# Adaptive-norm trunk block mixing RWKV, retention and mLSTM heads, with feed-forward

A Trainium2 kernel in Tile, and a series of changes to it. Each change is traced through the code, then its result is given.

The kernel works through the sequence in blocks of 512 tokens, keeps features on the 128 partitions, and spills intermediates such as `sp_rw`, `sp_mix` and `sp_x1` to DRAM tiles. Generator lanes yield lists of matmuls, and the `Sched` object collects the operations of every engine and emits them by lane and block priority. For RWKV, `rwkv_p` builds the masked products `ATA` and `ATB` and the raw blocks `Nt`, `rwkv_i` completes the triangular inverse `XF`, and `rwkv_c` carries the state `St` through four chunks of 64 tokens. PSUM is split by tag into four `dn`, two `mx`, one `ch` and one `ml` tile of 512 fp32 columns, one bank each. Waits between engines and the reuse of slots follow from the recorded reads and writes of each tile.

## The inputs

The reference program's inputs, by name, type and shape:

~~~text
x: float32 [1, 2048, 1024]
c: float32 [1, 1024]
ada_w: float32 [1, 1024, 6144]
ada_b: float32 [1, 6144]
norm_mix: float32 [1, 1024]
norm_ffn: float32 [1, 1024]
w_in: float32 [1, 1024, 3976]
mix_gn: float32 [1, 1024]
rwkv_mu: float32 [1, 1408]
rwkv_w0: float32 [1, 384]
rwkv_w2: float32 [1, 64, 384]
rwkv_a0: float32 [1, 384]
rwkv_a2: float32 [1, 64, 384]
rwkv_g2: float32 [1, 128, 384]
rwkv_k_k: float32 [1, 384]
rwkv_k_a: float32 [1, 384]
rwkv_r_k: float32 [1, 6, 64]
mlstm_conv_w: float32 [1, 4, 768]
mlstm_conv_b: float32 [1, 768]
mlstm_i_b: float32 [1, 4]
mlstm_f_b: float32 [1, 4]
w_out: float32 [1, 1024, 1024]
ffn_w_in: float32 [1, 1024, 5632]
ffn_w_out: float32 [1, 2816, 1024]
final_norm: float32 [1024]
~~~

## The kernel

This version passes the check below. Parts that the changes do not touch are left out, as marked.

~~~python
import math
from contextlib import ExitStack
import numpy as np
import concourse.bass as bass
import concourse.tile as tile
from concourse import mybir
from concourse._compat import with_exitstack
F32 = mybir.dt.float32
F32R = mybir.dt.float32r
AF = mybir.ActivationFunctionType
ALU = mybir.AluOpType
AX = mybir.AxisListType
P = 128
D = 1024
KT = 8
T = 512
TT = T // P
W = 256
NW = T // W
CH = 64
NCH = W // CH
DFF = 2816
NFF = DFF // P
FG = 4
EPS_RMS = 1e-6
EPS_GN = 1e-5
KEEP = ("wout", "wfi", "wfo")
KAP = 0.5 * math.exp(-0.5)
PCOL_SPEC = [
# ... lines 30 to 33 left out
PCOL = {}
# ... lines 35 to 38 left out
NPC = _o
CONST_SPEC = [
# ... lines 41 to 43 left out
CONST = {}
# ... lines 45 to 48 left out
NCO = _o
FF_GROUPS = [(0,4),(4,2),(6,4),(10,4),(14,4),(18,4)]
CFG = dict(w=4, raw=4, big=9, g=4, x=8, tmp=5, per=2, vd=1, nt=2, inv=1, xi=1, pr=1, x2=1, ld=2, wg=2, t1=4, gb=4, base=1, mt=2, mc=8,
           cv=1, mb=1, r1=4, dn=4, mx=2, ch=1, ml=1, bc=2, s2=1, hold=1.5, margin=0.16, warm=18, ahead=2, sm=1, a1=2, wm=0, wc=0.4, fa=True, ff=True, fh=True, pes=True, nw=5, ws=2, fp=(0, 3, 6))
PRIO = dict(W=99, U=-20, A=-8, G=2, F=3, C=-7.5, P=-5, M=-4.9, S=-4)
PRIO_PE = dict(W=99, U=-20, A=0, G=10, F=11, C=-5, P=-4.9, M=-4.8, S=-6)
class Sched:
    ENG = ("pe", "dve", "act", "pool", "dma")
    def __init__(self, prio, margin):
        self.ops = []
        self.stage = ("A", 0)
        self.prio = prio
        self.margin = margin
        self.flags = set()
        self.hist = {}
        self.bufs = {}
        self.psum = set()
        self.changes = 0
    def tile(self, pool, shape, dt, tag, bufs, name):
        t = pool.tile(shape, dt, tag=tag, name=name, bufs=bufs)
        self.hist.setdefault(tag, []).append(t.tensor.name)
        self.bufs[tag] = bufs
        if tag in ("dn", "mx", "ch", "ml"):
            self.psum.add(t.tensor.name)
        return t
# ... lines 74 to 96 left out
    def ports(self, eng, fn, aps):
        if eng == "pool":
            return True
        if eng != "dve":
            return False
        src = [x for x in aps[1:] if x.free_size() > 1 and x.tensor.name not in self.psum]
        if len(src) > 1:
            return True
        return fn in ("copy", "scalar") and len(src) == 1 and aps[0].tensor.name not in self.psum
    @staticmethod
    def mode(aps):
        up = lambda v: 32 if v <= 32 else 64 if v <= 64 else 128
        k, m = up(aps[1].partition_size()), up(aps[1].free_size())
        return (k, 128 if k == 128 and m == 32 else m)
    LAT = {
# ... lines 112 to 152 left out
    def emit(self):
# ... lines 154 to 157 left out
        def edge(i, j):
            succ[i].append(j)
            left[j] += 1
# ... lines 161 to 188 left out
        def key(j, e):
            op = self.ops[j]
            lane, blk = op[1]
            if e == "dve" and len(op[2]) > 1:
                return 90.0, j
            return self.prio[e == "pe"][lane] + 10.0 * blk, j
        def met(i, r, slot=False):
            if slot and self.ops[i][0] == "dma" and r:
                r += 1.1
            ready[i] = max(ready[i], r)
            left[i] -= 1
            if not left[i]:
                for e in self.ops[i][2]:
                    heapq.heappush(soon[e], (ready[i], i))
        def grant(tag):
            while free[tag] and queue[tag]:
                met(touch[queue[tag].pop()][0], heapq.heappop(free[tag]), True)
# ... lines 206 to 216 left out
        def wakes():
            return min(ready[x] for x in tiled) + CFG["hold"]
# ... lines 219 to 302 left out
def trunk(ctx: ExitStack, tc: tile.TileContext, a: dict):
    nc = tc.nc
    K = CFG
    S = a["xT"].shape[1]
    NB = S // T
    PSUM = bass.MemoryType.PSUM
    DRAM = bass.MemoryType.DRAM
    cp = ctx.enter_context(tc.tile_pool(name="cp", bufs=1))
    wp = ctx.enter_context(tc.tile_pool(name="wp", bufs=K["w"]))
    bp = ctx.enter_context(tc.tile_pool(name="bp", bufs=K["big"]))
    gp = ctx.enter_context(tc.tile_pool(name="gp", bufs=K["g"]))
    xp = ctx.enter_context(tc.tile_pool(name="xp", bufs=K["x"]))
    tp = ctx.enter_context(tc.tile_pool(name="tp", bufs=K["tmp"]))
    rp = ctx.enter_context(tc.tile_pool(name="rp", bufs=2))
    mp_ = ctx.enter_context(tc.tile_pool(name="mp", bufs=1))
    ms = ctx.enter_context(tc.tile_pool(name="ms", bufs=2))
    pd = ctx.enter_context(tc.tile_pool(name="pd", bufs=K["dn"], space=PSUM))
    px = ctx.enter_context(tc.tile_pool(name="px", bufs=K["mx"], space=PSUM))
    pc = ctx.enter_context(tc.tile_pool(name="pc", bufs=K["ch"], space=PSUM))
    pl = ctx.enter_context(tc.tile_pool(name="pl", bufs=K["ml"], space=PSUM))
    dr = ctx.enter_context(tc.tile_pool(name="dr", bufs=1, space=DRAM))
    L = Sched((PRIO, PRIO_PE), K["margin"])
# ... lines 325 to 344 left out
    tr_ = L.wrap("pe", nc.tensor.transpose, "tr")
    def mmi(out, l, r, start, stop):
        return mm_, (out, l, r), dict(start=start, stop=stop)
    def tri(out, src, idn):
        return tr_, (out, src, idn), {}
    uid = [0]
    def nm(s):
        uid[0] += 1
        return f"{s}_{uid[0]}"
    def dps():
        return L.tile(pd, [P, 512], F32, "dn", K["dn"], nm("dn"))
    def xps():
        return L.tile(px, [P, 512], F32, "mx", K["mx"], nm("mx"))
    def cps():
        return L.tile(pc, [P, 512], F32, "ch", K["ch"], nm("ch"))
    def lps():
        return L.tile(pl, [P, 512], F32, "ml", K["ml"], nm("ml"))
    def tmp():
        return L.tile(tp, [P, 512], F32, "tmp", K["tmp"], nm("tmp"))
    def R2(tag, bufs):
        return L.tile(rp, [P, 512], F32, tag, bufs, nm(tag))
    def R1(tag, bufs):
        return L.tile(rp, [P, 256], F32, tag, bufs, nm(tag))
    def M2():
        return L.tile(mp_, [P, 512], F32, "mt", K["mt"], nm("mt"))
    def M1():
        return L.tile(mp_, [P, 256], F32, "r1", K["r1"], nm("r1"))
    def small(n, tag):
        return L.tile(ms, [P, n], F32, tag, 2, nm(tag))
    n0 = CONST["bones1"][1]
    const = cp.tile([P, n0], F32, name="const")
    dma(const, a["const"][:, 0:n0])
    const2 = cp.tile([P, NCO - n0], F32, name="const2")
    pcol = cp.tile([P, NPC], F32, name="pcol")
    dma(pcol, a["pcol"])
    cond = L.tile(bp, [P, D], F32, "big", K["big"], nm("cond"))
    dma(cond, a["c"].to_broadcast([P, D]))
    def C(name, lo=0, n=None):
        s, e = CONST[name]
        if s < n0:
            return const[:, s + lo:(e if n is None else s + lo + n)]
        return const2[:, s - n0 + lo:(e if n is None else s + lo + n) - n0]
    def pcs(name, j=0, n=1):
        s, _ = PCOL[name]
        return pcol[:, s + j:s + j + n]
    ident = C("ident", 0, P)
    ones = C("ones")
    der = cp.tile([P, 64], F32, name="der")
    DER = {}
    dpos = [0]
    def derive(name, n):
        s = dpos[0]
        dpos[0] += n
        DER[name] = der[:, s:s + n]
        return DER[name]
# ... lines 400 to 407 left out
    mhalf = cp.tile([P, 8], F32, name="mhalf")
    nc.vector.memset(mhalf, -0.5)
    bones = cp.tile([P, P], F32R, name="bones")
    acopy(bones, C("bones1"))
    lwa = cp.tile([P, 2, 384], F32R, name="lwa")
    lg2 = cp.tile([P, 2, 384], F32R, name="lg2")
    gb = cp.tile([P, 8], F32, name="gb")
# ... lines 415 to 418 left out
    def ada(j, m, pool, tag, bufs, out):
        w = L.tile(pool, [P, D], F32, tag, bufs, nm("adaw"))
        dma(w, a["adaT"][j * D + m * P:j * D + (m + 1) * P, :])
        stt(w, w, 0.5, cond, ALU.mult, ALU.mult, accum_out=out)
    mod = [cp.tile([P, KT], F32, name=f"mod{j}") for j in range(2, 6)]
    g_m, sh_f, sc_f, g_f = mod
    modm = [cp.tile([P, 2], F32, name=f"modm{k}") for k in range(KT)]
    g1f = cp.tile([P, KT], F32, name="g1f")
    def gsh_m(k):
        return modm[k][:, 1:2], modm[k][:, 0:1]
    def ada_late():
        yield wait("start")
        for j in (2, 3, 4, 5):
            for m in range(KT):
                ada(j, m, gp, "g", K["g"], mod[j - 2][:, m:m + 1])
            tt(mod[j - 2], mod[j - 2], pcs("ada_b", j * 8, 8), ALU.add)
            yield []
        stt(g1f, sc_f, 1.0, pcs("norm_ffn", 0, 8), ALU.add, ALU.mult)
        L.flags.add("ada")
    def warm():
        ps = lps()
        for _ in range(K["warm"]):
            yield [(mmw, (ps[:, 0:P], ident, ident), dict(start=True, stop=True))]
    def wait(*names):
        return lambda: all(n in L.flags for n in names)
# ... lines 444 to 446 left out
    def split_in(src, n, parts, key, keep):
# ... lines 448 to 455 left out
        raw = L.tile(wp, [P, 512], F32, "wraw", K["raw"], nm("wraw"))
        dma(raw[:, 0:n], src)
        if keep:
            saved[key] = dr.tile([P, 2, n], F32, name=nm("wsave"))
# ... lines 460 to 482 left out
    def wcol(w, k):
        if isinstance(w[0], list):
            n = KT // len(w[0])
            k, i = k % n, k // n
            return w[0][i][:, k * P:(k + 1) * P], w[1][i][:, k * P:(k + 1) * P]
        t, c = w[k // 4], slice((k % 4) * P, (k % 4 + 1) * P)
        return t[:, 0, c], t[:, 1, c]
    def wsrc(name, i):
        src = a[name][i]
        return src if len(src.shape) == 2 else flat(src)
    def wpiece(src, n, key, keep):
        t = L.tile(wp, [P, 2, 512], F32R, "w", K["w"], nm("w"))
        split_in(src, n, [(t[:, :, 0:n], None, 0, n)], key, keep)
        return t
    def wslot(name, i):
        src = wsrc(name, i)
        return [wpiece(src[:, h * 512:h * 512 + 512], 512, (name, i, h), name in KEEP) for h in range(2)]
    def mm3(ps, whi, wlo, xhi, xlo, first, last):
        return [mmi(ps, whi, xhi, first, False), mmi(ps, whi, xlo, False, False), mmi(ps, wlo, xhi, False, last)]
    class Sumsq:
        def __init__(self, n=T):
            self.acc = None
            self.n = n
            self.pss = []
        def add(self, xt, fast=False, own=False):
            if self.acc is None:
                self.acc = L.tile(tp, [P, 512], F32, "acc", K["bc"], nm("acc"))[:, 0:self.n]
                act(self.acc, xt, AF.Square)
            else:
                sq = xt if own else tmp()[:, 0:self.n]
                act(sq, xt, AF.Square)
                (tt if fast else ett)(self.acc, self.acc, sq, ALU.add)
        def adds(self, xs):
            self.acc = L.tile(tp, [P, 512], F32, "acc", K["bc"], nm("acc"))[:, 0:self.n]
            self.pss = [dps() for _ in range(self.n // P)]
            for k, xt in enumerate(xs):
                sq = tmp()[:, 0:self.n]
                act(sq, xt, AF.Square)
                yield [mmi(ps[:, 0:1], sq[:, i * P:(i + 1) * P], ones[:, 0:1], k == 0, k == KT - 1)
                       for i, ps in enumerate(self.pss)]
        def fin(self, extra=None, far=False):
            n = self.n // P
            st = small(TT, "rst")
            rs = small(TT, "rrs")
            if self.pss:
                for i, ps in enumerate(self.pss):
                    ts(st[:, i:i + 1], ps[:, 0:1], 1.0 / D, EPS_RMS, ALU.mult, ALU.add)
            elif extra is None:
# ... lines 531 to 534 left out
            else:
                ps = dps()
                yield [mmi(ps[:, i:i + 1], s_[:, i * P:(i + 1) * P], ones[:, 0:1], s_ is self.acc, s_ is extra)
                       for i in range(n) for s_ in (self.acc, extra)]
                sums_ = ps[:, 0:n]
            if not self.pss:
                ts(st[:, 0:n], sums_, 1.0 / D, EPS_RMS, ALU.mult, ALU.add)
            gtt(rs[:, 0:n], st[:, 0:n], mhalf[:, 0:n], ALU.pow)
            dg = self.acc
            if far:
                ps = dps()
                yield [tri(ps[0:n, 0:P], rs[:, 0:n], ident)]
                acopy(dg[0:n, 0:P], ps[0:n, 0:P])
                row = dr.tile([n, P], F32, name=nm("row"))
                dma(row, dg[0:n, 0:P])
                dma(dg.rearrange("p (i t) -> p i t", t=P), row[None, :, :].to_broadcast([P, n, P]))
                return dg
            ps = dps()
            yield [mmi(ps[:, i * P:(i + 1) * P], rs[:, i:i + 1].to_broadcast([P, P]), ident, True, True) for i in range(n)]
            if extra is not None:
                return ps[:, 0:self.n]
            acopy(dg, ps[:, 0:self.n])
            return dg
    def split_mod(xt, bc, g, sh, own=False):
        t = xt if own else tmp()
        stt(t, xt, g, bc, ALU.mult, ALU.mult)
        h = L.tile(bp, [P, 2, T], F32R, "big", K["big"], nm("h"))
        act(h[:, 0, :], t, AF.Identity, bias=sh)
        stt(h[:, 1, :], t, sh, h[:, 0, :].bitcast(F32), ALU.add, ALU.subtract)
        return h
    def xload(b, k):
        xt = L.tile(xp, [P, T], F32, "x", K["x"], nm("x"))
        dma(xt, a["xT"][k * P:(k + 1) * P, b * T:(b + 1) * T])
        return xt
    def xtmp(b, k):
        t = tmp()
        dma(t, a["xT"][k * P:(k + 1) * P, b * T:(b + 1) * T])
        return t
    def rows_a(b, out):
        q = Sumsq()
        for k in range(KT):
            q.add(xtmp(b, k), own=True)
            yield []
        out.append((yield from q.fin(far=CFG['fa'])))
    def prep_a(b, bc):
        return [split_mod(xtmp(b, k), bc, *gsh_m(k), own=True) for k in range(KT)]
    carry = cp.tile([P, 11], F32, name="carry")
# ... lines 582 to 591 left out
    def step():
        while hooks:
            try:
                r = next(hooks[0])
            except StopIteration:
                hooks.pop(0)
                continue
            if r:
                yield r
            return
    def flush():
        while hooks:
            yield from step()
    def flat(q):
        return q.rearrange("p k c -> p (k c)")
    def col_tiles(srcs, hT, use, pair=True):
        n = 0
        if pair and len(srcs) > 1:
            sl = [wslot(*q) for q in srcs[0:2]]
            pss = [dps(), dps()]
            for k0 in (0, 4):
                for w, ps in zip(sl, pss):
                    for k in range(k0, k0 + 4):
                        yield mm3(ps, *wcol(w, k), hT[k][:, 0, :], hT[k][:, 1, :], k == 0, k == KT - 1)
            nxt = wslot(*srcs[2]) if len(srcs) > 2 else None
            for i in range(2):
                use(i, pss[i])
                yield from step()
            n = 2
# ... lines 621 to 631 left out
    def g1_rwkv(b, hT, done=()):
        sp_rw[b] = [dr.tile([P, T], F32, name=nm("sprw")) for _ in range(9)]
        sp_lo[b] = [dr.tile([2, P, T], F32, name=nm("splo")) for _ in range(2)]
        order = [9, 10, 0, 3, 6, 1, 4, 7, 2, 5, 8]
        def use(i, ps):
# ... lines 637 to 643 left out
            if b < NB - 1:
                vcopy(carry[:, j:j + 1], ps[:, T - 1:T])
            if j == 9:
                act(t[0:64, :], t[0:64, :], AF.Tanh)
# ... lines 648 to 652 left out
            else:
                lo = L.tile(tp, [P, T], F32R, "tmp", K["tmp"], nm("lo"))
                hi = L.tile(tp, [P, T], F32R, "tmp", K["tmp"], nm("hi"))
                acopy(hi, t)
                ett(lo, t, hi.bitcast(F32), ALU.subtract)
                dma(sp_lo[b][j - 9][0], hi.bitcast(F32))
                dma(sp_lo[b][j - 9][1], lo.bitcast(F32))
            if i % 3 == 1 and i > 1:
                L.flags.add(f"r{b}.{(i - 4) // 3}")
        for i, ps in enumerate(done):
            use(i, ps)
        n = len(done)
        yield from col_tiles([("winA", j) for j in order[n:]], hT, lambda i, ps: use(i + n, ps), pair=not n)
    def g1_rest(b, hT):
        sp_qk[b] = dr.tile([768, T], F32, name=nm("spqk"))
        sp_ret[b] = dr.tile([4, P, T], F32, name=nm("spret"))
        sp_o[b] = dr.tile([3, P, T], F32, name=nm("spo"))
        sp_g[b] = dr.tile([2, P, T], F32, name=nm("spg"))
        sp_v[b] = dr.tile([T, 640], F32, name=nm("spv"))
        gsb[b] = L.tile(ms, [P, TT, 8], F32, "gsb", 3, nm("gsb"))
        order = [11 + j for j in range(6)] + [20 + j for j in range(4)] + [17 + j for j in range(3)] + [24, 25]
        def use(i, ps):
            t = tmp()
            if i < 6:
                acopy(t, ps)
                dma(sp_qk[b][i * P:(i + 1) * P, :], t)
            elif i < 10:
                acopy(t, ps)
                dma(sp_ret[b][i - 6], t)
            elif i < 13:
# ... lines 683 to 689 left out
        def load(q):
            half, k = slots[q]
            return wpiece(a["winB"][half, :, k, :], 324, ("winB", half, k), "winB" in KEEP)
        ahead = [load(0), load(1)]
        for q, (half, k) in enumerate(slots):
            if k == 0:
                pss = [dps() for _ in range(TT)]
            w = ahead.pop(0)
            if q + 2 < len(slots):
                ahead.append(load(q + 2))
            wh, wl = w[:, 0, 0:324], w[:, 1, 0:324]
            for i in range(TT):
                o = pss[i][:, 0:324]
                xh = hT[k][:, 0, i * P:(i + 1) * P]
                xl = hT[k][:, 1, i * P:(i + 1) * P]
                yield [mmi(o, xh, wh, k == 0, False), mmi(o, xl, wh, False, False),
                       mmi(o, xh, wl, False, k == KT - 1)]
                if k == KT - 1:
                    t = tmp()
                    acopy(t[:, 0:324], pss[i][:, 0:324])
                    n = 324 if half == 0 else 316
                    dma(sp_v[b][i * P:(i + 1) * P, half * 324:half * 324 + n], t[:, 0:n])
                    if half == 1:
                        gcopy(gsb[b][:, i, :], t[:, 316:324])
            if k % 3 == 2 or k == KT - 1:
                yield from step()
        yield from col_tiles([("winA", j) for j in order], hT, use, pair=False)
        L.flags.add(f"t{b}")
    rS = [cp.tile([P, P], F32, name=f"rS{p}") for p in range(3)]
    rSd = [cp.tile([P, P], F32, name=f"rSd{p}") for p in range(3)]
    nbuf = [dr.tile([16, 32, 32], F32, name=f"nbuf{i}") for i in range(2)]
    xbuf = [dr.tile([8, 65, 64], F32, name=f"xbuf{i}") for i in range(2)]
    def setup_late():
        dma(const2, a["const"][:, n0:])
        for w, n in ((lwa, "lora_wa"), (lg2, "lora_g2")):
            t = tmp()
            dma(t[:, 0:384], a[n])
            acopy(w[:, 0, :], t[:, 0:384])
            ett(w[:, 1, :], t[:, 0:384], w[:, 0, :].bitcast(F32), ALU.subtract)
        dma(gb, a["gate_b"])
# ... lines 730 to 735 left out
    def diag(t, u):
        v = t.rearrange("g r c -> (g r c)").rearrange("(q x) -> q x", x=65 * 32)
        return v[:, u * 1024:u * 1024 + 1024].rearrange("q (o r t) -> q o r t", o=8, t=64)[:, :, :, 0:32]
    rk_count = [0]
    def rwkv_shared(b, w):
        out = []
        for i in range(2):
            t = L.tile(rp, [P, 2, W], F32R, "wg", K["wg"], nm("wg"))
            dma(t.bitcast(F32), sp_lo[b][i][:, :, w * W:(w + 1) * W].rearrange("u p t -> p u t"))
            out.append(t)
        return out
    def pairs(v):
        return v.rearrange("p (q e t) -> p q e t", e=2, t=CH)
    def sums(out, v):
        t = L.tile(rp, [P, 2, W], F32R, "s2", K["s2"], nm("s2"))
        acopy(t[:, 0, :], v)
        ett(t[:, 1, :], v, t[:, 0, :].bitcast(F32), ALU.subtract)
        return [mmi(out, bones, t[:, i, :], i == 0, i == 1) for i in range(2)]
    def rwkv_p(b, w, p, wal, gl):
        sl = slice(w * W, (w + 1) * W)
        kw = R1("ld", K["ld"])
        dma(kw, sp_rw[b][3 + p][:, sl])
# ... lines 758 to 764 left out
        L2 = xps()
        cs_ = slice(p * P, (p + 1) * P)
        yield [x for o, wt, v, rows in ((L1[:, 0:W], lwa, wal, slice(0, 64)), (L2[:, 0:W], lwa, wal, slice(64, 128)),
                                        (L2[:, W:2 * W], lg2, gl, slice(0, 128)))
               for x in mm3(o, wt[rows, 0, cs_], wt[rows, 1, cs_], v[rows, 0, :], v[rows, 1, :], True, True)]
        tw = R1("t1", K["t1"])
# ... lines 771 to 778 left out
        gt = R1("gb", K["gb"])
        acopy(gt, L2[:, W:2 * W])
        gts(tw, tw, 1.0, None, ALU.add)
        cum = R1("t1", K["t1"])
# ... lines 783 to 785 left out
        d3 = d.rearrange("p (c t) -> p c t", t=CH)
        tt(d3, c3, c3[:, :, 31:32].to_broadcast([P, NCH, CH]), ALU.subtract)
        dfac = L.tile(ms, [P, NCH + 1], F32, "dfac", 3, nm("dfac"))
        gtt(dfac[:, 0:NCH - 1], d3[:, 0:NCH - 1, CH - 1], c3[:, 1:NCH, 31], ALU.add)
        gcopy(dfac[:, NCH - 1:NCH], d3[:, NCH - 1, CH - 1:CH])
        gcopy(dfac[:, NCH:NCH + 1], c3[:, 0, 31:32])
        act(dfac, dfac, AF.Exp, scale=-KAP)
        e1 = L.tile(rp, [P, NCH, CH + 1], F32, "e1x", 1, nm("e1x"))
# ... lines 794 to 800 left out
        def qe(v):
            return v.rearrange("p (q e) t -> p q e t", e=2)
        AR = R2("AR", K["per"])
        AR4 = AR.rearrange("p (q x t) -> p q x t", x=4, t=CH)
        AR = AR.rearrange("p (c t) -> p c t", t=P)
        for e in range(2):
            stt(AR4[:, :, 3 * e, :], k3[:, e:NCH:2, :], DER["nkk"][:, p:p + 1], e1[:, e:NCH:2, 0:CH], ALU.mult, ALU.mult)
        gtt(AR4[:, :, 1:3, :], qe(r3), qe(e1[:, :, 1:CH + 1]), ALU.mult)
        BK = R2("BK", 1)
        BK4 = BK.rearrange("p (q x t) -> p q x t", x=4, t=CH)
        BK = BK.rearrange("p (c t) -> p c t", t=P)
# ... lines 812 to 814 left out
        for e in range(2):
            stt(BK4[:, :, 3 * e, :], b1.rearrange("p (c t) -> p c t", t=CH)[:, e:NCH:2, :], DER["kkh"][:, p:p + 1],
                rec.rearrange("p (c t) -> p c t", t=CH)[:, e:NCH:2, :], ALU.mult, ALU.mult)
        ts(ta, ta, DER["kah"][:, p:p + 1], DER["kac"][:, p:p + 1], ALU.mult, ALU.add)
        k2 = ta
# ... lines 820 to 830 left out
        pB = psB.rearrange("p (c t) -> p c t", t=P)
        yield [mmi(q[:, c, :], BK[h * 64:h * 64 + 64, c, :], AR[h * 64:h * 64 + 64, c, :], True, True)
               for c in range(NCH) for h, q in enumerate((pA, pB))]
        Nt = R1("Nt", K["nt"])
        N4 = Nt.rearrange("p (q h t) -> p q h t", h=2, t=CH)
        for e in range(2):
            es = slice(e * 64, e * 64 + 64)
            for h, ps_ in enumerate((psA, psB)):
                acopy(N4[es, :, h, :], ps_.rearrange("p (q x t) -> p q x t", x=4, t=CH)[es, :, 3 * e, :])
        mAT = C("maskAT")[:, None, :].to_broadcast([P, NCH // 2, 2 * P])
        ATs = []
        for ps_, tg in ((psA, "ATA"), (psB, "ATB")):
            t = R2(tg, K["per"])
            tt(t.rearrange("p (q y) -> p q y", q=NCH // 2), ps_.rearrange("p (q y) -> p q y", q=NCH // 2), mAT, ALU.mult)
            ATs.append(t.rearrange("p (c t) -> p c t", t=P))
        ATA, ATB = ATs
        pbt = xps()
        pvt = xps()
        yield [tri(pbt[:, c * P:(c + 1) * P], BK[:, c, :], ident) for c in range(NCH)] + [
            tri(pvt[:, q * P:(q + 1) * P], vs[:, q * P:(q + 1) * P], ident) for q in range(NCH // 2)]
        BKt = R2("BKt", K["per"])
        acopy(BKt, pbt)
        BKt = BKt.rearrange("p (c j) -> p c j", j=P)
        UV = R2("UV", K["per"])
        acopy(UV.rearrange("p (q e i) -> p q e i", e=2, i=P),
              pvt[:, 0:W].rearrange("p (q i) -> p q i", i=P)[:, :, None, :].to_broadcast([P, NCH // 2, 2, P]))
        UV = UV.rearrange("p (c i) -> p c i", i=P)
        nb = nbuf[rk_count[0] % 2]
# ... lines 859 to 861 left out
        for e in range(2):
            for u in range(2):
                r0 = e * 64 + u * 32
                dma(nb5[e, u], Nt.rearrange("p (g v t) -> p g v t", g=4, v=2)[r0:r0 + 32, :, u, :])
        blk = L.tile(rp, [P, 32, 32], F32, "base", K["base"], nm("base"))
        dma(blk, nb[:, None, :, :].to_broadcast([16, 8, 32, 32]))
        gset(blk.rearrange("p s t -> p (s t)")[:, 0:1024:33], 1.0)
        xi = L.tile(rp, [P, 4, 32], F32, "xi", K["xi"], nm("xi"))
        gcopy(xi, C("xinit").rearrange("p (c t) -> p c t", t=32))
        pr = R1("pr", K["pr"])
        for u in range(2):
            lo = u * 16
            n = 2 + 2 * u
            for t in range(1, 16):
                pv = pr[:, 0:n * (t + 1)].rearrange("p (c s) -> p c s", c=n)
                tt(pv, blk[:, lo:lo + t + 1, lo + t][:, None, :].to_broadcast([P, n, t + 1]), xi[:, 0:n, lo:lo + t + 1], ALU.mult)
                reduce(xi[:, 0:n, lo + t], pv, AX.X, ALU.add)
            if u == 0:
                pv = pr[:, 0:256].rearrange("p (t s) -> p t s", s=16)
                for c in range(2):
                    tt(pv, blk[:, 0:16, 16:32].rearrange("p s t -> p t s"), xi[:, c, None, 0:16].to_broadcast([P, 16, 16]), ALU.mult)
                    reduce(xi[:, c, 16:32], pv, AX.X, ALU.add)
        for u in range(2):
            dma(diag(xb_, u), xi[:, 2 * u:2 * u + 2, :])
        return dict(b=b, w=w, p=p, AR=AR, ATA=ATA, ATB=ATB, BKt=BKt, UV=UV, Nt=Nt, xb=xb_, dfac=dfac, bonus=bonus, gt=gt)
    def rwkv_i(c_):
        Nt, xb_ = c_["Nt"], c_["xb"]
        ATA, ATB, UV = c_["ATA"], c_["ATB"], c_["UV"]
        XF = R1("XF", K["x2"])
        for e in range(2):
            dma(XF[e * 64:e * 64 + 64, :].rearrange("r (g c) -> r g c", c=64),
                xb_[4 * e:4 * e + 4, 0:64, :].rearrange("g r c -> r g c"))
        X1 = R1("inv", K["inv"])
        vtrans(X1, XF)
        W2 = Nt
        def joined(t):
            return t.rearrange("p (g c) -> p g c", c=64)
        pss = [xps(), xps()]
        yield [mmi(pss[e][e * 64 + 32:e * 64 + 64, g * 64:g * 64 + 32], Nt[e * 64:e * 64 + 32, g * 64 + 32:g * 64 + 64],
                   X1[e * 64:e * 64 + 32, g * 64:g * 64 + 32], True, True) for g in range(4) for e in range(2)]
        for e in range(2):
            r1 = slice(e * 64 + 32, e * 64 + 64)
            vcopy(joined(W2[r1, :])[:, :, 0:32], joined(pss[e][r1, 0:256])[:, :, 0:32])
        pss = [xps(), xps()]
        zs = []
        for c in range(NCH):
            q, e = divmod(c, 2)
            us_, ys = slice(e * 64, e * 64 + 64), slice(64 - e * 64, 128 - e * 64)
            zs += [mmi(pss[0][us_, 256 + q * P + h * 64:320 + q * P + h * 64], AT[ys, c, us_], UV[ys, c, h * 64:h * 64 + 64],
                       True, True) for h, AT in enumerate((ATA, ATB))]
        yield zs + [mmi(pss[e][e * 64:e * 64 + 32, g * 64 + 32:g * 64 + 64], W2[e * 64 + 32:e * 64 + 64, g * 64:g * 64 + 32],
                        XF[e * 64 + 32:e * 64 + 64, g * 64 + 32:g * 64 + 64], True, True) for g in range(4) for e in range(2)]
        for e in range(2):
            r0 = slice(e * 64, e * 64 + 32)
            vcopy(joined(XF[r0, :])[:, :, 32:64], joined(pss[e][r0, 0:256])[:, :, 32:64])
        acopy(Nt, pss[0][:, 256:512])
        c_["XF"] = XF.rearrange("p (g c) -> p g c", c=64)
    def rwkv_c(c_):
        b, w, p = c_["b"], c_["w"], c_["p"]
        AR, ATA, ATB, BKt, UV, XF, Z = (c_[n] for n in ("AR", "ATA", "ATB", "BKt", "UV", "XF", "Nt"))
        dfac, bonus, gt = c_["dfac"], c_["bonus"], c_["gt"]
        first = (b == 0 and w == 0)
        sl = slice(w * W, (w + 1) * W)
        St, Sd = rS[p], rSd[p]
        if not first:
            for h in range(2):
                hs = slice(h * 64, h * 64 + 64)
                gts(St[hs, hs], St[hs, hs], dfac[hs, NCH:NCH + 1], None, ALU.mult)
        Y = R1("Y", 1)
        for c in range(NCH):
            q, e = divmod(c, 2)
            us_, ys = (slice(0, 64), slice(64, 128)) if e == 0 else (slice(64, 128), slice(0, 64))
            ps = cps()
            zero = first and c == 0
            us = L.tile(rp, [P, P], F32, "us", 1, nm("us"))
            if zero:
                vcopy(us[us_, :], Z[us_, q * P:(q + 1) * P])
            else:
                yield [mmi(ps[:, 0:P], AR[:, c, :], St, True, True)]
                acopy(Y[ys, q * P:(q + 1) * P], ps[ys, 0:P])
                tt(us[us_, :], ps[us_, 0:P], Z[us_, q * P:(q + 1) * P], ALU.add)
            yield [mmi(ps[us_, P + h * 64:P + h * 64 + 64], XF[us_, 2 * q + h, :], us[us_, h * 64:h * 64 + 64], True, True)
                   for h in range(2)]
            vcopy(UV[us_, c, :], ps[us_, P:2 * P])
            hh = (slice(0, 64), slice(64, 128))
            ym = [mmi(ps[ys, 384 + h * 64:448 + h * 64], AT[:, c, ys], UV[:, c, h * 64:h * 64 + 64], True, True)
                  for h, AT in enumerate((ATA, ATB))]
            sm = [mmi(ps[hs, 256 + h * 64:320 + h * 64], BKt[:, c, hs], UV[:, c, hs], True, True) for h, hs in enumerate(hh)]
            yield [ym[0], sm[e], ym[1], sm[1 - e]]
            if not zero:
                gts(Sd, St, dfac[:, c:c + 1], None, ALU.mult)
            for h in range(2):
                hs = slice(h * 64, h * 64 + 64)
                src = ps[hs, 256 + h * 64:320 + h * 64]
                if zero:
                    ts(St[hs, hs], src, dfac[hs, c:c + 1], None, ALU.mult)
                else:
                    stt(St[hs, hs], src, dfac[hs, c:c + 1], Sd[hs, hs], ALU.mult, ALU.add)
            if zero:
                vcopy(Y[ys, q * P:(q + 1) * P], ps[ys, 384:512])
            else:
                tt(Y[ys, q * P:(q + 1) * P], ps[ys, 384:512], Y[ys, q * P:(q + 1) * P], ALU.add)
        yn = head_norm(Y, 4, 64, Y, "w")
        pt = cps()
        yield [tri(pt[:, i * P:(i + 1) * P], yn[:, i * P:(i + 1) * P], ident) for i in range(2)]
        stt(bonus, pt[:, 0:W], pcs("gain", 2 + p), bonus, ALU.mult, ALU.add)
        m = R1("m", 1)
        for e in range(2):
            gtt(pairs(m)[:, :, e, :], pairs(bonus)[:, :, 1 - e, :], pairs(gt)[:, :, e, :], ALU.mult)
        dma(sp_mix[b][2 + p][:, sl], m)
    def head_norm(src, n, w, out, px_):
        st = small(24, px_ + "st")
        ag = small(8, px_ + "ag")
        for g in range(n):
            bnst(st[:, g * 6:g * 6 + 6], src[:, g * w:(g + 1) * w])
            bnag(ag[:, g * 2:g * 2 + 2], st[:, g * 6:g * 6 + 6])
        rs = small(4, px_ + "rs")
        agv = ag.rearrange("p (g s) -> p g s", s=2)
        gts(rs[:, 0:n], agv[:, 0:n, 1], EPS_GN, None, ALU.add)
        gtt(rs[:, 0:n], rs[:, 0:n], mhalf[:, 0:n], ALU.pow)
        yn = out
        for g in range(n):
            ts(yn[:, g * w:(g + 1) * w], src[:, g * w:(g + 1) * w], ag[:, 2 * g:2 * g + 1], rs[:, g:g + 1],
               ALU.subtract, ALU.mult)
        return yn
    tS = [cp.tile([P, P], F32, name=f"tS{p}") for p in range(2)]
    qp = cp.tile([P, 2, 2, P], F32, name="qp")
    def retention(b, i):
        t0 = b * T + i * P
        first = (b == 0 and i == 0)
        sl = slice(i * P, (i + 1) * P)
        if first:
            for p in range(2):
# ... lines 995 to 1019 left out
        for e in range(2):
            hs = slice(e * 64, e * 64 + 64)
            acopy(qp[hs, :, e, :], q3[hs, 0:2, :])
        pA = lps()
        yield [mmi(pA[:, p * 256:(p + 1) * 256], q3[:, 2 + p, :], qp[:, p, :, :].rearrange("p e t -> p (e t)"), True, True)
               for p in range(2)]
        A = M2()
# ... lines 1027 to 1034 left out
        for p in range(2):
            if not first:
                b_.append(mmi(psY[:, p * P:(p + 1) * P], qd[:, p * P:(p + 1) * P], tS[p], True, False))
            for h in range(2):
                c0 = p * P + h * 64
                b_.append(mmi(psY[:, c0:c0 + 64], A[:, (2 * p + h) * P:(2 * p + h + 1) * P], vt[:, c0:c0 + 64],
                              first, first or h == 1))
        yield b_
        yn = head_norm(psY, 4, 64, M1(), "t")
        pS = lps()
        yield [mmi(pS[c0 % P:c0 % P + 64, c0:c0 + 64], kt[:, c0:c0 + 64], vt[:, c0:c0 + 64], True, True)
               for c0 in range(0, 256, 64)]
        for p in range(2):
            for h in range(2):
                hs = slice(h * 64, h * 64 + 64)
                src = pS[hs, p * P + h * 64:p * P + h * 64 + 64]
                if first:
                    vcopy(tS[p][hs, hs], src)
                else:
                    stt(tS[p][hs, hs], tS[p][hs, hs], pcs("rdec", p)[hs, :], src, ALU.mult, ALU.add)
# ... lines 1055 to 1059 left out
    mC = cp.tile([96, 4, 97], F32, name="mC")
    mrow = cp.tile([P, 5, P], F32, name="mrow")
    mmx = cp.tile([4, NB * TT + 1], F32, name="mmx")
# ... lines 1063 to 1089 left out
    def ml_conv(b, w):
        tiles = []
        for j in range(8):
            raw = L.tile(mp_, [P, W + 4], F32, "cv", K["cv"], nm("cv"))
# ... lines 1094 to 1102 left out
            y = L.tile(mp_, [P, 256], F32, "mc", K["mc"], nm("mc"))
# ... lines 1104 to 1113 left out
    def mlstm(b, i, qk):
        first = (b == 0 and i == 0)
        ci = b * TT + i
        sl = slice(i * P, (i + 1) * P)
        wo = (i % (W // P)) * P
        q = [t[0:96, wo:wo + P] for t in qk[0:4]]
# ... lines 1120 to 1123 left out
        va = L.tile(mp_, [P, 4, 97], F32, "va", K["mb"], nm("va"))
        dma(va[:, :, 0:96], sp_v[b][i * P:(i + 1) * P, 256:640].rearrange("t (h e) -> t h e", e=96))
        gset(va[:, :, 96:97], 1.0)
        ot = L.tile(mp_, [P, 3, P], F32, "ot", K["mb"], nm("ot"))
# ... lines 1128 to 1130 left out
        R = mrow[0:4, :, :]
        vcopy(R[:, 0:2, :], pg[0:4, 0:2 * P].rearrange("p (a t) -> p a t", t=P))
        lf, gi, bb, mr = [R[:, j, :] for j in range(4)]
        gi_, x2_, lf_, mr_ = [mrow[32 * j:32 * j + 4, 4, :] for j in range(4)]
# ... lines 1135 to 1138 left out
        scan(mr, lf, gi, mp, ALU.add, ALU.max)
        vcopy(mn, mr[:, P - 1:P])
        bl = bb[:, P - 1:P]
        sc = small(8, "msc")
# ... lines 1143 to 1147 left out
        xr = dr.tile([4, P], F32, name=nm("xr"))
        dma(xr, x1)
        E = M2()
# ... lines 1151 to 1154 left out
        pq = lps()
        yield [tri(pq[:, 0:P], mrow[:, 4, :], ident), mmi(pq[:, P:P + 4], ones[0:4, :], sc[0:4, 2:6], True, True)]
        colt = small(20, "mcol")
        vcopy(colt[:, 0:4], pq[:, 0:4])
        act(colt[:, 4:12].rearrange("p (a h) -> p a h", h=4), pq[:, 32:96].rearrange("p (a c) -> p a c", c=32)[:, :, 0:4], AF.Exp)
        act(colt[:, 12:16], pq[:, 96:100], AF.Exp, bias=pcs("lnc"))
# ... lines 1161 to 1165 left out
        psS = lps()
        yield [mmi(psS[:, h * P:(h + 1) * P], k[h], q[h], True, True) for h in range(4)]
        tt(E, E, psS, ALU.mult)
        num = L.tile(mp_, [P, 4, 97], F32, "num", 1, nm("num"))
        if not first:
            pj = lps()
            pj3 = pj[:, 0:388].rearrange("p (h e) -> p h e", e=97)
            yield [mmi(pj3[:, h, :], q[h], mC[:, h, :], True, True) for h in range(4)]
            tt(num, pj3, iw[:, :, None].to_broadcast([P, 4, 97]), ALU.mult)
        pi = lps()
        pi3 = pi[:, 0:388].rearrange("p (h e) -> p h e", e=97)
        yield [mmi(pi3[:, h, :], E[:, h * P:(h + 1) * P], va[:, h, :], True, True) for h in range(4)]
        if first:
            vcopy(num, pi3)
        else:
            tt(num, num, pi3, ALU.add)
# ... lines 1182 to 1187 left out
        pC3 = pC[0:96, 0:388].rearrange("p (h e) -> p h e", e=97)
        yield [mmi(pC3[:, h, :], kt3[:, h, :], va[:, h, :], True, True) for h in range(4)]
        if first:
            vcopy(mC, pC3)
        else:
            gtt(mC, mC, cd[0:96, :, None].to_broadcast([96, 4, 97]), ALU.mult)
# ... lines 1194 to 1209 left out
    def mix_tiles(b):
        if b not in sp_mix:
            sp_mix[b] = [dr.tile([P, T], F32, name=nm("spmix")) for _ in range(KT)]
# ... lines 1213 to 1218 left out
        def can():
            b, w, p = units[n[0]]
            return f"r{b}.{p}" in L.flags and cdone[0] > n[0] - K["per"]
# ... lines 1222 to 1235 left out
    def lane_c():
        for i, (b, w, p) in enumerate(units):
            yield wait(f"i{i}")
            L.stage = ("C", b)
            mix_tiles(b)
            yield from rwkv_c(cs.pop(i))
            cdone[0] = i + 1
            if (w, p) == (NW - 1, 2):
                L.flags.add(f"mr{b}")
    def lane_m():
        for b in range(NB):
            yield wait(f"t{b}")
            L.stage = ("M", b)
            mix_tiles(b)
            ml_gates(b)
            for w in range(NW):
                qk = ml_conv(b, w)
                for i in range(w * (W // P), (w + 1) * (W // P)):
                    yield from mlstm(b, i, qk)
                    yield from retention(b, i)
            L.flags.add(f"mm{b}")
    x1 = {}
    sp_x1 = {}
    def g2_prep(b):
        mT = []
        for k in range(KT):
            t = tmp()
            dma(t, sp_mix[b][k])
            m = L.tile(bp, [P, 2, T], F32R, "big", K["big"], nm("mT"))
            acopy(m[:, 0, :], t)
            ett(m[:, 1, :], t, m[:, 0, :].bitcast(F32), ALU.subtract)
            mT.append(m)
        return mT
    def g2(b, mT):
        x1[b] = []
        if b:
            sp_x1[b] = [dr.tile([P, T], F32, name=nm("spx1")) for _ in range(KT)]
        q = Sumsq()
        def use(j, ps):
            xt = (xtmp if b else xload)(b, j)
            stt(xt, ps, g_m[:, j:j + 1], xt, ALU.mult, ALU.add)
            if b:
                dma(sp_x1[b][j], xt)
            else:
                x1[b].append(xt)
            q.add(xt, j > 5)
        yield from col_tiles([("wout", j) for j in range(KT)], mT, use)
        return q
    def prep_h2(b, bc):
        h2 = []
        for k in range(KT):
            if b:
                xt = tmp()
                dma(xt, sp_x1[b][k])
            else:
                xt = x1[b][k]
            h2.append(split_mod(xt, bc, g1f[:, k:k + 1], sh_f[:, k:k + 1], own=b > 0))
        return h2
    def x1_load(b):
        for k in range(KT if b else 0):
            xt = L.tile(xp, [P, T], F32, "x", K["x"], nm("x"))
            dma(xt, sp_x1[b][k])
            x1[b].append(xt)
    def ffn1(f0, nf, h2, first):
        gts_ = []
        pg = [None]
        def use(i, ps):
            if i % 2 == 0:
                pg[0] = ps
                return
            t = tmp()
            act(t, pg[0], AF.Tanh, scale=0.5)
            stt(t, t, 1.0, ps, ALU.add, ALU.mult)
            stt(t, pg[0], 0.5, t, ALU.mult, ALU.mult)
            g = L.tile(gp, [P, 2, T], F32R, "g", K["g"], nm("g"))
            acopy(g[:, 0, :], t)
            ett(g[:, 1, :], t, g[:, 0, :].bitcast(F32), ALU.subtract)
            gts_.append(g)
# ... lines 1314 to 1330 left out
    def final(b, q):
        bc = yield from q.fin(far=CFG['ff'])
        for k in range(KT):
            t = x1[b][k]
            stt(t, t, pcs("final_norm", k), bc, ALU.mult, ALU.mult)
            dma(a["outT"][k * P:(k + 1) * P, b * T:(b + 1) * T], t)
            if k % 2:
                yield []
    def finish(b, slot, gts_):
# ... lines 1340 to 1342 left out
        def out(y, q, h, extra=None):
            bc = yield from q.fin(extra)
            c0 = b * T + h * W
            for k in range(KT):
                (tt if h else gtt)(y[k], y[k], bc, ALU.mult)
                dma(a["outT"][k * P:(k + 1) * P, c0:c0 + W], y[k])
                if k % 2:
                    yield []
        for h in range(2):
# ... lines 1352 to 1354 left out
            for j in range(KT):
# ... lines 1356 to 1360 left out
                t = L.tile(mp_, [P, 256], F32, "mc", K["mc"], nm("y")) if h == 0 else R1(*(("t1", K["t1"]) if j < 4 else (
# ... lines 1362 to 1375 left out
    def row_h2(q, out):
        out.append((yield from q.fin(far=CFG['fh'])))
    def dense():
# ... lines 1379 to 1386 left out
        def ada_first(m):
            for j in (1, 0):
                ada(j, m, *((gp, "g", K["g"]) if j else (bp, "big", K["big"])), modm[m][:, j:j + 1])
# ... lines 1390 to 1398 left out
        for m in range(KT):
# ... lines 1400 to 1412 left out
            else:
                ett(x0[m], x0[m], bc, ALU.mult)
                h = L.tile(bp, [P, 2, T], F32R, "big", K["big"], nm("h"))
# ... lines 1416 to 1433 left out
        def g1(b):
            hT = prep_a(b, bcs.pop(0))
            yield from g1_rwkv(b, hT)
            yield from g1_rest(b, hT)
            yield from flush()
# ... lines 1439 to 1490 left out
    def put(name, v):
        s, e = CONST[name]
        c[:v.shape[0], s:s + v.shape[1]] = v
# ... lines 1494 to 1542 left out
def _prep(inp):
    f = lambda n: np.asarray(inp[n])
    x = f("x")[0]
    S = x.shape[0]
    const, rdec, cs = _consts(S)
    def tiles(w, cols, n=P):
        wc = w[:, cols]
        return np.ascontiguousarray(wc.reshape(w.shape[0] // P, P, len(cols) // n, n).transpose(2, 1, 0, 3))
# ... lines 1551 to 1569 left out
    def put(name, v):
        s, e = PCOL[name]
        pcol[:v.shape[0], s:e] = v
# ... lines 1573 to 1598 left out
def kernel(**inputs):
# ... lines 1600 to 1602 left out
    S = arrays["xT"].shape[1]
    nc = _bacc.Bacc("TRN2", target_bir_lowering=False, num_devices=1)
    aps = {}
    for name, v in arrays.items():
        aps[name] = nc.dram_tensor("in_" + name, v.shape, mybir.dt.from_np(v.dtype), kind="ExternalInput").ap()
    aps["outT"] = nc.dram_tensor("out_0", (D, S), F32, kind="ExternalOutput").ap()
# ... lines 1609 to 1613 left out
~~~

## The check

Each version is built for the chip and then run in the instruction-level simulator with its race detector on. The run must end, and the outputs must be finite and agree with the reference within bounds. A version can fail by a data race (a PSUM bank conflict among them), a semaphore race, a deadlock, NaN or inf, wrong values, a read of memory that it has not written, or a refusal by the build. The simulator fills memory that was never written with NaN and refuses most reads of bytes that still belong to an earlier tile. Tile gives a tile its slot at its first write; tiles of one tag take their slots in the order in which the code first writes them, while other ready work may be reordered; a deadlock over slots is found when the kernel is built.

## Change 1, to the kernel above

This one passes the check and is taken as given; some later changes start from it.

~~~diff
--- before.py
+++ after.py
@@ -914,11 +914,10 @@
         for e in range(2):
             r0 = slice(e * 64, e * 64 + 32)
             vcopy(joined(XF[r0, :])[:, :, 32:64], joined(pss[e][r0, 0:256])[:, :, 32:64])
-        acopy(Nt, pss[0][:, 256:512])
         c_["XF"] = XF.rearrange("p (g c) -> p g c", c=64)
     def rwkv_c(c_):
         b, w, p = c_["b"], c_["w"], c_["p"]
-        AR, ATA, ATB, BKt, UV, XF, Z = (c_[n] for n in ("AR", "ATA", "ATB", "BKt", "UV", "XF", "Nt"))
+        AR, ATA, ATB, BKt, UV, XF = (c_[n] for n in ("AR", "ATA", "ATB", "BKt", "UV", "XF"))
         dfac, bonus, gt = c_["dfac"], c_["bonus"], c_["gt"]
         first = (b == 0 and w == 0)
         sl = slice(w * W, (w + 1) * W)
@@ -933,19 +932,17 @@
             us_, ys = (slice(0, 64), slice(64, 128)) if e == 0 else (slice(64, 128), slice(0, 64))
             ps = cps()
             zero = first and c == 0
+            yield ([] if zero else [mmi(ps[:, 0:P], AR[:, c, :], St, True, False)]) + [
+                mmi(ps[us_, 0:64], ATA[:, c, us_], UV[:, c, 0:64], zero, zero),
+                mmi(ps[us_, 64:128], ATB[:, c, us_], UV[:, c, 64:128], zero, True)]
             us = L.tile(rp, [P, P], F32, "us", 1, nm("us"))
-            if zero:
-                vcopy(us[us_, :], Z[us_, q * P:(q + 1) * P])
-            else:
-                yield [mmi(ps[:, 0:P], AR[:, c, :], St, True, True)]
-                acopy(Y[ys, q * P:(q + 1) * P], ps[ys, 0:P])
-                tt(us[us_, :], ps[us_, 0:P], Z[us_, q * P:(q + 1) * P], ALU.add)
+            acopy(us[us_, :], ps[us_, 0:P])
             yield [mmi(ps[us_, P + h * 64:P + h * 64 + 64], XF[us_, 2 * q + h, :], us[us_, h * 64:h * 64 + 64], True, True)
                    for h in range(2)]
             vcopy(UV[us_, c, :], ps[us_, P:2 * P])
             hh = (slice(0, 64), slice(64, 128))
-            ym = [mmi(ps[ys, 384 + h * 64:448 + h * 64], AT[:, c, ys], UV[:, c, h * 64:h * 64 + 64], True, True)
-                  for h, AT in enumerate((ATA, ATB))]
+            ym = [mmi(ps[ys, 0:64], ATA[:, c, ys], UV[:, c, 0:64], zero, zero),
+                  mmi(ps[ys, 64:128], ATB[:, c, ys], UV[:, c, 64:128], zero, True)]
             sm = [mmi(ps[hs, 256 + h * 64:320 + h * 64], BKt[:, c, hs], UV[:, c, hs], True, True) for h, hs in enumerate(hh)]
             yield [ym[0], sm[e], ym[1], sm[1 - e]]
             if not zero:
@@ -957,10 +954,7 @@
                     ts(St[hs, hs], src, dfac[hs, c:c + 1], None, ALU.mult)
                 else:
                     stt(St[hs, hs], src, dfac[hs, c:c + 1], Sd[hs, hs], ALU.mult, ALU.add)
-            if zero:
-                vcopy(Y[ys, q * P:(q + 1) * P], ps[ys, 384:512])
-            else:
-                tt(Y[ys, q * P:(q + 1) * P], ps[ys, 384:512], Y[ys, q * P:(q + 1) * P], ALU.add)
+            acopy(Y[ys, q * P:(q + 1) * P], ps[ys, 0:P])
         yn = head_norm(Y, 4, 64, Y, "w")
         pt = cps()
         yield [tri(pt[:, i * P:(i + 1) * P], yn[:, i * P:(i + 1) * P], ident) for i in range(2)]
~~~

## Change 2, to the kernel above

~~~diff
--- before.py
+++ after.py
@@ -914,7 +914,6 @@
         for e in range(2):
             r0 = slice(e * 64, e * 64 + 32)
             vcopy(joined(XF[r0, :])[:, :, 32:64], joined(pss[e][r0, 0:256])[:, :, 32:64])
-        acopy(Nt, pss[0][:, 256:512])
         c_["XF"] = XF.rearrange("p (g c) -> p g c", c=64)
     def rwkv_c(c_):
         b, w, p = c_["b"], c_["w"], c_["p"]
~~~

The change removes the copy of `pss[0][:, 256:512]` into `Nt` at the end of `rwkv_i`, leaving `rwkv_c` as it was. Two things are to be checked: whether `Nt`, read as `Z` in `rwkv_c`, holds the `ATA`/`ATB` times `UV` products when `us` is formed, and whether those products reach `us` for both the `zero` chunk and the later chunks.

In `rwkv_p`, `acopy(N4[es, :, h, :], ...)` runs for two `e` and two `h` and fills all 128 partitions and 256 columns of `Nt` with `BK` times `AR` blocks. In `rwkv_i` the alias `W2 = Nt` takes one more write for each `e`, to rows `r1` and the first 32 columns of each group of 64. The `zs` products land in `pss[0]` columns 256 to 511, and with the copy gone no instruction reads them. `Nt` arrives in `rwkv_c` initialised, but it holds the wrong matrix.

`zero` is true only for chunk 0 of `b == 0 and w == 0`, where `vcopy(us[us_, :], Z[us_, q * P:(q + 1) * P])` makes that matrix the whole of `us`. Every other chunk runs `tt(us[us_, :], ps[us_, 0:P], Z[us_, q * P:(q + 1) * P], ALU.add)`. The products reach `us` on neither path.

`XF` times `us` becomes `UV[us_, c, :]`, which feeds `ym` for `Y` and `sm` for `St`, so the state carries the error forward. Every operand is finite and ordered; the run ends with wrong outputs.

Verdict: it gives wrong values.

Result: the version gave wrong values.

~~~text
output 0 (1, 2048, 1024): relative error 4.185e-02 (under 2e-2 is asked for); farthest at (0, 1593, 694): -0.587986409664154 for 15.68153190612793
~~~

## Change 3, on top of change 1

~~~diff
--- before.py
+++ after.py
@@ -886,7 +886,6 @@
         return dict(b=b, w=w, p=p, AR=AR, ATA=ATA, ATB=ATB, BKt=BKt, UV=UV, Nt=Nt, xb=xb_, dfac=dfac, bonus=bonus, gt=gt)
     def rwkv_i(c_):
         Nt, xb_ = c_["Nt"], c_["xb"]
-        ATA, ATB, UV = c_["ATA"], c_["ATB"], c_["UV"]
         XF = R1("XF", K["x2"])
         for e in range(2):
             dma(XF[e * 64:e * 64 + 64, :].rearrange("r (g c) -> r g c", c=64),
@@ -903,14 +902,8 @@
             r1 = slice(e * 64 + 32, e * 64 + 64)
             vcopy(joined(W2[r1, :])[:, :, 0:32], joined(pss[e][r1, 0:256])[:, :, 0:32])
         pss = [xps(), xps()]
-        zs = []
-        for c in range(NCH):
-            q, e = divmod(c, 2)
-            us_, ys = slice(e * 64, e * 64 + 64), slice(64 - e * 64, 128 - e * 64)
-            zs += [mmi(pss[0][us_, 256 + q * P + h * 64:320 + q * P + h * 64], AT[ys, c, us_], UV[ys, c, h * 64:h * 64 + 64],
-                       True, True) for h, AT in enumerate((ATA, ATB))]
-        yield zs + [mmi(pss[e][e * 64:e * 64 + 32, g * 64 + 32:g * 64 + 64], W2[e * 64 + 32:e * 64 + 64, g * 64:g * 64 + 32],
-                        XF[e * 64 + 32:e * 64 + 64, g * 64 + 32:g * 64 + 64], True, True) for g in range(4) for e in range(2)]
+        yield [mmi(pss[e][e * 64:e * 64 + 32, g * 64 + 32:g * 64 + 64], W2[e * 64 + 32:e * 64 + 64, g * 64:g * 64 + 32],
+                   XF[e * 64 + 32:e * 64 + 64, g * 64 + 32:g * 64 + 64], True, True) for g in range(4) for e in range(2)]
         for e in range(2):
             r0 = slice(e * 64, e * 64 + 32)
             vcopy(joined(XF[r0, :])[:, :, 32:64], joined(pss[e][r0, 0:256])[:, :, 32:64])
~~~

The change removes from `rwkv_i` the `zs` matmuls into `pss[0][:, 256:512]` and the `ATA`, `ATB`, `UV` lookups that fed them. Two things are to be checked: whether no later instruction reads `pss[0][:, 256:512]` or needs its products, and whether the remaining matmuls write every element of `pss[e]` that the copy into `XF` reads.

The second `pss` pair is local to `rwkv_i`. In the version it starts from, its only readers are the two copies into `XF[r0, :]`, which take `joined(pss[e][r0, 0:256])[:, :, 32:64]`, all below column 256. `rwkv_c` unpacks `ATA`, `ATB` and `UV` from `c_` itself and issues its own matmuls on them. Columns 256 to 511 have no consumer.

The kept list runs four `g` and two `e` and writes rows `e * 64` to `e * 64 + 31`, columns `g * 64 + 32` to `g * 64 + 63`. For each `e` the copy reads those same 32 rows and four groups of 32 columns, 4096 elements. Every matmul has start set; by the Trainium skill's PSUM page that clears written-bits and not data, so earlier groups stay readable.

The list first writes `pss[0]`, then `pss[1]`, the order of their creation. The two `mx` slots come free when the first pair has been copied into `W2`, which these matmuls read as an operand anyway, so no circle arises.

Verdict: it passes the check.

Result: the version passed the check.

## Change 4, on top of change 1

This one passes the check and is taken as given; a later change starts from it.

~~~diff
--- before.py
+++ after.py
@@ -914,10 +914,11 @@
         for e in range(2):
             r0 = slice(e * 64, e * 64 + 32)
             vcopy(joined(XF[r0, :])[:, :, 32:64], joined(pss[e][r0, 0:256])[:, :, 32:64])
+        acopy(Nt, pss[0][:, 256:512])
         c_["XF"] = XF.rearrange("p (g c) -> p g c", c=64)
     def rwkv_c(c_):
         b, w, p = c_["b"], c_["w"], c_["p"]
-        AR, ATA, ATB, BKt, UV, XF = (c_[n] for n in ("AR", "ATA", "ATB", "BKt", "UV", "XF"))
+        AR, ATA, ATB, BKt, UV, XF, Z = (c_[n] for n in ("AR", "ATA", "ATB", "BKt", "UV", "XF", "Nt"))
         dfac, bonus, gt = c_["dfac"], c_["bonus"], c_["gt"]
         first = (b == 0 and w == 0)
         sl = slice(w * W, (w + 1) * W)
~~~

## Change 5, on top of change 3

~~~diff
--- before.py
+++ after.py
@@ -907,6 +907,7 @@
         for e in range(2):
             r0 = slice(e * 64, e * 64 + 32)
             vcopy(joined(XF[r0, :])[:, :, 32:64], joined(pss[e][r0, 0:256])[:, :, 32:64])
+        acopy(Nt, pss[0][:, 256:512])
         c_["XF"] = XF.rearrange("p (g c) -> p g c", c=64)
     def rwkv_c(c_):
         b, w, p = c_["b"], c_["w"], c_["p"]
~~~

The change adds a copy of `pss[0][:, 256:512]` into `Nt` at the end of `rwkv_i`, whose matmul list stays as it was. Two things are to be checked: whether matmuls into the second `pss[0]` tile write columns 256 to 511 before the copy reads them, and whether nothing after the copy needs the earlier contents of `Nt`.

The second `pss = [xps(), xps()]` in `rwkv_i` is followed by one matmul list, whose outputs are `pss[e][e * 64:e * 64 + 32, g * 64 + 32:g * 64 + 64]`. With `g` up to 3 the highest column written is 255. The copy reads all 128 partitions of columns 256 to 511, and this tile has no writer there.

Tag `mx` has two slots, so the tile reuses a bank. The first `pss` pair also stops below column 256. Earlier, `pbt` was filled by four transposes of 128 columns, all 512, and `psA` and `psB` by four products of 128 columns each. The upper half of the bank therefore still belongs to an earlier `mx` tile when the copy reads it, and the simulator refuses such a read.

As for `Nt`, `rwkv_c` no longer unpacks it, and the reads through `W2` come before the copy. Nothing needs `Nt` afterwards, so a chip would only move stale words into a dead tile; the broken rule is the simulator's.

Verdict: it reads memory that it has not written, or goes out of bounds.

Result: the version read memory that it had not written, or went out of bounds.

~~~text
RuntimeError: Attempt to read data for psum tensor mx_911_1046 (id: 131) accessed memory that's potentially conflicting with
  - mx_900_1035 (line 68, id: 127)
~~~

## Change 6, on top of change 4

~~~diff
--- before.py
+++ after.py
@@ -914,7 +914,6 @@
         for e in range(2):
             r0 = slice(e * 64, e * 64 + 32)
             vcopy(joined(XF[r0, :])[:, :, 32:64], joined(pss[e][r0, 0:256])[:, :, 32:64])
-        acopy(Nt, pss[0][:, 256:512])
         c_["XF"] = XF.rearrange("p (g c) -> p g c", c=64)
     def rwkv_c(c_):
         b, w, p = c_["b"], c_["w"], c_["p"]
~~~

The change removes the copy of `pss[0][:, 256:512]` into `Nt` from `rwkv_i`, keeping the `zs` matmuls and the binding of `Nt` to `Z` in `rwkv_c`. Two things are to be checked: whether no instruction in `rwkv_c` takes `Z` as an operand, and whether the `pss[0]` tile is released correctly with its columns 256 to 511 written by `zs` and no copy following.

In `rwkv_c` the name `Z` occurs once, in the unpacking of `c_`, and the key `"Nt"` is still in the dictionary that `rwkv_p` returns. `us` is written by `acopy(us[us_, :], ps[us_, 0:P])`, after the matmuls on `ATA[:, c, us_]` and `ATB[:, c, us_]` have added the products into `ps`. `Y` is copied from `ps[ys, 0:P]`. No instruction has `Z` as an operand, so what `Nt` holds at the end of `rwkv_i` affects no value.

The accessors of the second `pss[0]` are now eight `zs` matmuls, four matmuls with `e` equal to 0, and one copy of columns below 256. Release depends on every accessor, writers included, so the unread columns hold the slot until `zs` is done, and the first write of the next `mx` tile in that slot waits for that release.

The removed copy was a reader of `pss[0]` and a writer of `Nt`. Without it both tiles have one accessor fewer and no wait is added, so the two `mx` and two `Nt` slots can form no new circle.

Verdict: it passes the check.

Result: the version passed the check.

## Change 7, on top of change 3

~~~diff
--- before.py
+++ after.py
@@ -947,7 +947,10 @@
                     ts(St[hs, hs], src, dfac[hs, c:c + 1], None, ALU.mult)
                 else:
                     stt(St[hs, hs], src, dfac[hs, c:c + 1], Sd[hs, hs], ALU.mult, ALU.add)
-            acopy(Y[ys, q * P:(q + 1) * P], ps[ys, 0:P])
+            if zero:
+                vcopy(Y[ys, q * P:(q + 1) * P], ps[ys, 384:512])
+            else:
+                tt(Y[ys, q * P:(q + 1) * P], ps[ys, 384:512], Y[ys, q * P:(q + 1) * P], ALU.add)
         yn = head_norm(Y, 4, 64, Y, "w")
         pt = cps()
         yield [tri(pt[:, i * P:(i + 1) * P], yn[:, i * P:(i + 1) * P], ident) for i in range(2)]
~~~

The change replaces the single copy of `ps[ys, 0:P]` into `Y` with a copy of `ps[ys, 384:512]` for the `zero` chunk and an add of it to `Y` otherwise. Two things are to be checked: whether `ps[ys, 384:512]` holds the `ym` results when read, and whether `Y[ys, q * P:(q + 1) * P]` already holds the `AR` times `St` part when the add reads it.

Inside the chunk loop `ps` is a local tile with 512 columns. Its writers are the `AR`, `ATA` and `ATB` matmuls and both `ym` matmuls in columns 0 to 127, the `XF` matmuls in 128 to 255, and `sm` at `256 + h * 64` to `320 + h * 64`, so up to 383. `ym` targets `ps[ys, 0:64]` and `ps[ys, 64:128]`. Nothing writes columns 384 to 511.

In a unit with `b == 0 and w == 0`, chunk 0 takes the `zero` branch, and `vcopy(Y[ys, q * P:(q + 1) * P], ps[ys, 384:512])` reads that unwritten range. The simulator stops at this read of PSUM; a chip would put stale words into `Y`.

`Y` is a second fault. `R1("Y", 1)` makes it anew, and no line before the `tt` stores the `AR` times `St` part in it, so chunk 1 would read `Y[0:64, 0:128]` unwritten. That comes later: tag `ch` has one slot, and chunk 1's `ps` cannot be written until chunk 0's `vcopy` releases it.

Verdict: it reads memory that it has not written, or goes out of bounds.

Result: the version read memory that it had not written, or went out of bounds.

~~~text
RuntimeError: Attempt to read data for psum tensor ch_928_1063 (id: 137) accessed memory that's uninitialized
~~~
